# A change to a kernel

A Trainium2 kernel in raw Bass. Each change is traced through the code before it is run; then its result is given, and at the end why.

## The inputs

From the reference program:

~~~python
D_MODEL = 1024
BATCH = 1
SEQ = 512
DEPTH = 1
HEAD_DIM = 64
ATT_WIDTH = D_MODEL // 2
RWKV_WIDTH = D_MODEL - ATT_WIDTH
ATT_HEADS = ATT_WIDTH // HEAD_DIM
RWKV_HEADS = RWKV_WIDTH // HEAD_DIM
MIX_WIDTH = ATT_WIDTH + RWKV_WIDTH
DILATED_PATTERNS = ((128, 1), (512, 4), (2048, 16))
DECAY_LORA = 64
AAA_LORA = 64
GATE_LORA = 128
SHIFT_WIDTH = 3 * RWKV_WIDTH + DECAY_LORA + AAA_LORA + GATE_LORA
IN_WIDTH = 3 * ATT_WIDTH + SHIFT_WIDTH
PEER_N_KEYS = 128
PEER_N_EXPERTS = PEER_N_KEYS * PEER_N_KEYS
PEER_HEADS = 8
PEER_KEY_DIM = 256
PEER_TOPK = 16
PEER_TOKEN_BLOCK = 128
NORM_EPS = 1e-6
LNX_EPS = 64e-5
MASK_VALUE = -1e30
RET_W = 3 * D_MODEL // 8
RET_HEADS = RET_W // HEAD_DIM
HGRN_W = 3 * D_MODEL // 8
HGRN_HEADS = HGRN_W // HEAD_DIM
HGRN_DK = HEAD_DIM
GLA_W = D_MODEL // 4
GLA_HEADS = GLA_W // HEAD_DIM
GLA_DK = HEAD_DIM // 2
GLA_QK = GLA_HEADS * GLA_DK
GLA_GATE_RANK = 16
GLA_TAU = 16.0
D_MIX = RET_W + HGRN_W + GLA_W
CHUNK = 64
ROPE_BASE = 10000.0
def setup_inputs(seed=0):
    out = dict(first_inputs(seed))
    for name, value in second_inputs(seed + 1).items():
        if name != "x":
            out[name + "_2"] = value
    return out
def setup_inputs(seed=0):
    import zlib
    import numpy as np
    out = dict(_drawn_inputs(seed))
    spreads = {}
    factors = {'norm1_g': 4.017,
     'q_norm_g': 8.0,
     'k_norm_g': 8.0,
     'w_decay_up': 6.894,
     'k_k': 3.93,
     'k_a': 3.237,
     'lnx_g': 8.0,
     'lnx_b': 8.0,
     'norm2_g': 8.0,
     'peer_w_query': 3.061,
     'peer_sub_keys1': 3.006,
     'peer_sub_keys2': 3.229,
     'peer_u': 3.38,
     'peer_v': 3.004,
     'norm_mix_2': 5.812,
     'norm_ffn_2': 6.405,
     'ret_norm_2': 8.0,
     'hgrn_norm_2': 8.0,
     'gla_ba_2': 8.0,
     'gla_norm_2': 8.0,
     'router_group_b_2': 8.0,
     'router_expert_b_2': 34.868,
     'norm_final_2': 8.861}
    for name, (base, spread) in spreads.items():
        noise = np.random.default_rng([zlib.crc32(name.encode()), seed]).standard_normal(out[name].shape)
        drawn = base * np.exp(spread * noise) if base else spread * noise
        out[name] = jnp.asarray(drawn.astype(out[name].dtype))
    for name, factor in factors.items():
        out[name] = (out[name] * factor).astype(out[name].dtype)
    return out
~~~

## The kernel

This version passes the check below. Parts that the changes do not touch are left out, as marked.

~~~python
from contextlib import ExitStack
import math
import numpy as np
import concourse.bass as bass
from concourse import mybir
ALU = mybir.AluOpType
ACT = mybir.ActivationFunctionType
AX = mybir.AxisListType
F32 = mybir.dt.float32
I32 = mybir.dt.int32
U32 = mybir.dt.uint32
P = 128
S = 512
TT = S // P
D = 1024
KD = D // P
HD = 64
# ... lines 18 to 20 left out
N_EXPERTS, N_GROUPS, PER_GROUP, D_EXPERT = 32, 4, 8, 256
# ... lines 22 to 24 left out
MOE_RING = 3
# ... lines 26 to 37 left out
def constant_tables():
# ... lines 39 to 51 left out
    dist = np.abs(tq - t)
    count = sum(((dist % d == 0) & (dist <= w // 2)).astype(np.float32) for w, d in ((128, 1), (512, 4), (2048, 16)))
# ... lines 54 to 79 left out
class Core:
    def __init__(self, nc, dram, ctx):
        self.nc, self.dram, self.ctx = nc, dram, ctx
        self.names = {}
        self.bank = [ctx.enter_context(nc.psum_tensor(f"bank{i}", [P, S], F32)) for i in range(8)]
    def sb(self, name, shape, dt=F32, ctx=None):
        n = self.names[name] = self.names.get(name, 0) + 1
        name = name if n == 1 else f"{name}_{n}"
        return (ctx or self.ctx).enter_context(self.nc.sbuf_tensor(name, shape, dt))
    def sems(self, ctx, *names):
        found = [ctx.enter_context(self.nc.semaphore(n)) for n in names]
        self.clear(found)
        return found if len(found) > 1 else found[0]
# ... lines 93 to 95 left out
            def _(sp):
                for s in sems:
                    sp.sem_clear(s)
    def col(self, name, i=0, n=1):
        at = VEC_AT[name][0]
        return self.vec[:, at + i:at + i + n] if isinstance(i, int) else self.vec[:, bass.ds(i + at, n)]
# ... lines 102 to 114 left out
class WeightRing:
    def __init__(self, core, items):
        self.core, self.items, self.issued = core, items, 0
        self.slots = core.sb("weight_slots", [P, RING, KD * S])
        self.loaded = [core.ctx.enter_context(core.nc.semaphore(f"weight_loaded{i}")) for i in range(RING)]
# ... lines 120 to 136 left out
def stage_load(core):
    nc = core.nc
    core.x = core.sb("x", [P, KD, S])
    core.vec = core.sb("vec", [P, NVEC])
    core.ident = core.sb("ident", [P, P])
    core.ones = core.sb("ones", [P, P])
    core.headones = core.sb("headones", [P, P])
    core.cond = core.sb("cond", [P, 2 * KD])
    core.mod = core.sb("mod", [P, 12 * KD])
    core.gain = core.sb("gain", [P, 4 * KD])
    n_rows = -(-(MOE_TILES + MOE_RING) * MOE_T // P) * P
    core.dispatched = nc.dram_tensor("dispatched", (n_rows, D), F32, kind="Internal").ap()
    core.answered = nc.dram_tensor("answered", (MOE_TILES * MOE_T, D), F32, kind="Internal").ap()
    with ExitStack() as st:
        in_loaded = core.sems(st, "in_loaded")
        with nc.Block() as block:
            @block.sync
            def _(sp):
                sp.dma_start(core.vec[:, :], core.dram["vec"]).then_inc(in_loaded, 16)
                core.ring.load(sp, RING)
            @block.scalar
            def _(act):
                act.dma_start(core.x[:, :, :], core.dram["xT"].rearrange("(k p) t -> p k t", p=P)).then_inc(in_loaded, 16)
                act.dma_start(core.ident[:, :], core.dram["ident"]).then_inc(in_loaded, 16)
                act.dma_start(core.ones[:, :], core.dram["ones"]).then_inc(in_loaded, 16)
                act.dma_start(core.headones[:, :], core.dram["headones"]).then_inc(in_loaded, 16)
                act.wait_ge(in_loaded, 80)
                act.activation(core.cond[:, :], core.vec[:, 0:2 * KD], ACT.Silu)
def stage_modulation(core, b, first):
    nc, ring = core.nc, core.ring
    n_items = 12
    with ExitStack() as st:
        acc = core.sb("mod_acc", [P, 2, 2, S], ctx=st)
        weighed, summed, mod_added = core.sems(st, "weighed", "summed", "mod_added")
        out = core.bank[0]
        mod = core.mod[:, 48 * b:48 * b + 48]
        with nc.Block() as block:
            @block.sync
            def _(sp):
                ring.load(sp, first + n_items + RING)
            @block.tensor
            def _(pe):
                for i in range(n_items):
                    pe.wait_ge(ring.used, first + i + 1)
                    for f in range(4):
                        for odd in range(2):
                            mm = pe.matmul(out[:, 4 * i + f:4 * i + f + 1], acc[:, i % 2, odd, f * P:f * P + P],
                                           core.ones[:, 0:1], start=odd == 0, stop=odd == 1)
                    mm.then_inc(summed, 1)
            @block.vector
            def _(dve):
                for i in range(n_items):
                    ring.arrived(dve, first + i)
                    w = ring.view(first + i)
                    if i >= 2:
                        dve.wait_ge(summed, i - 1)
# ... lines 193 to 201 left out
                dve.wait_ge(summed, n_items)
                dve.tensor_tensor(mod, out[:, 0:48], core.col("ada_b" if b == 0 else "b_ada_2", 0, 48),
# ... lines 204 to 206 left out
                for j in range(2):
                    dve.scalar_tensor_tensor(out=core.gain[:, (2 * b + j) * KD:(2 * b + j + 1) * KD],
                                             in0=mod[:, 8 + 24 * j:16 + 24 * j], scalar=1.0, in1=core.col(g[j], 0, 8),
                                             op0=ALU.add, op1=ALU.mult)
def stage_norm(core, out, gain, shift):
    nc, x, total = core.nc, core.x, core.bank[0]
    with ExitStack() as st:
        rms = core.sb("rms", [P, S], ctx=st)
        squared, summed, rooted, scaled, shifted = core.sems(
            st, "squared", "summed", "rooted", "scaled", "shifted")
        with nc.Block() as block:
            @block.scalar
            def _(act):
                for k in range(KD):
                    act.activation(out[:, k, :], x[:, k, :], ACT.Square).then_inc(squared, 1)
                act.wait_ge(summed, 1)
                act.activation(rms[:, :], total[:, :], ACT.Sqrt, scale=1.0 / D, bias=1e-6).then_inc(rooted, 1)
                if shift is not None:
                    for k in range(KD):
                        act.wait_ge(scaled, k + 2)
                        act.activation(out[:, k, :], out[:, k, :], ACT.Identity, bias=shift[:, k:k + 1]).then_inc(shifted, 1)
            @block.tensor
            def _(pe):
                for k in range(KD):
                    pe.wait_ge(squared, k + 1)
                    mm = pe.matmul(total[:, :], core.ones[:, :], out[:, k, :], start=k == 0, stop=k == KD - 1)
                mm.then_inc(summed, 1)
            @block.vector
            def _(dve):
                dve.wait_ge(rooted, 1)
                dve.reciprocal(rms[:, :], rms[:, :]).then_inc(scaled, 1)
                dve.wait_ge(scaled, 1)
                for k in range(KD):
                    dve.scalar_tensor_tensor(out=out[:, k, :], in0=x[:, k, :], scalar=gain[:, k:k + 1], in1=rms[:, :],
                                             op0=ALU.mult, op1=ALU.mult).then_inc(scaled, 1)
def stage_project(core, first, plan, rhs, only_dve=False):
    nc, ring = core.nc, core.ring
    units = []
    for i, (kind, evac) in enumerate(plan):
        n = ring.items[first + i].shape[1]
# ... lines 247 to 253 left out
    with ExitStack() as st:
        bank_full, act_emptied, dve_emptied = core.sems(st, "bank_full", "act_emptied", "dve_emptied")
        def evacuate(eng, parity, emptied):
            for u, (_, kind, f, rows, width, evac) in enumerate(units):
                if only_dve and parity or not only_dve and u % 2 == parity:
                    eng.wait_ge(bank_full, u + 1)
                    evac(eng, core.bank[u % NB][0:rows, 0:width], f).then_inc(emptied, 1)
        with nc.Block() as block:
            @block.sync
            def _(sp):
                ring.load(sp, first + len(plan) + RING)
            @block.tensor
            def _(pe):
                for u, (i, kind, f, rows, width, _) in enumerate(units):
                    ring.arrived(pe, first + i)
# ... lines 269 to 273 left out
                    w = ring.view(first + i)
# ... lines 275 to 280 left out
                    mm.then_inc(bank_full, 1)
                    if u + 1 == len(units) or units[u + 1][0] != i:
                        pe.wait_ge(bank_full, u + 1)
                        pe.sem_inc(ring.used, 1)
            @block.scalar
            def _(act):
                evacuate(act, 0, act_emptied)
            @block.vector
            def _(dve):
                evacuate(dve, 1, dve_emptied)
def copy_to(dest):
    def evac(eng, psum, f):
        d = dest(f)
        if eng.engine == mybir.EngineType.Activation:
            return eng.activation(d, psum, ACT.Copy)
        return eng.tensor_copy(d, psum)
    return evac
def stage_attention(core, qk, v, att):
    nc = core.nc
    with ExitStack() as st:
# ... lines 301 to 311 stand in the diff
        top = core.sb("top", [P, 8], ctx=st)
# ... lines 313 to 322 stand in the diff
            def _(sp):
                sp.dma_start(dist[:, :, :], core.dram["dist"]).then_inc(tables, 16)
                sp.dma_start(count[:, :, :], core.dram["count"]).then_inc(tables, 16)
                sp.dma_start(slopes[:, :], core.dram["slopes"]).then_inc(tables, 16)
                rows = core.dispatched.rearrange("(n p) d -> p n d", p=P)
                for n in range(0, rows.shape[1], KD // 2):
# ... lines 329 to 338 stand in the diff
            core.clear(sems)
# ... lines 340 to 379 stand in the diff
                        pe.wait_ge(copied, 4 * h + 4)
# ... lines 381 to 437 stand in the diff
                sp.wait_ge(slots_filled, 16 * n_fills)
def inputs_to_dram(inputs):
    a = {k: np.asarray(v) for k, v in inputs.items()}
    cols = []
    for name, n in VEC_COLS:
        flat = a[name].reshape(-1)
        if name in ("q_norm_g", "k_norm_g"):
            flat = np.tile(flat, 2)
        cols.append(flat.reshape(n, P).T)
    rows = lambda name: a[name][0]
    dram = {"vec": np.concatenate(cols, 1), "xT": a["x"][0].T, "positions": a["positions_2"]}
    for name, src in (("ada_w", "ada_w"), ("ada_w2", "w_ada_2"), ("w_in", "w_in"), ("w_in2", "w_in_2"), ("w_out", "w_out"),
                      ("w_out2", "w_out_2"), ("w_query", "peer_w_query"), ("g_up", "g_up"), ("wa2", "gla_wa2_2")):
        dram[name] = rows(src)
# ... lines 452 to 464 left out
        core = Core(nc, dram, ctx)
# ... lines 466 to 468 left out
        core.ring = WeightRing(core, cuts(dram["ada_w"], [512] * 12) + cuts(dram["ada_w2"], [512] * 12)
                               + cuts(dram["w_in"], IN1) + cuts(dram["w_out"], [512] * 2)
                               + cuts(dram["w_query"], [512] * 4) + cuts(dram["w_in2"], IN2)
                               + cuts(dram["w_out2"], [512] * 2))
# ... lines 473 to 479 left out
        with nc.Block() as block:
            @block.sync
            def _(sp):
                for i in range(max(0, ring.issued - RING), ring.issued):
                    ring.arrived(sp, i)
def first_block(core, first):
    nc = core.nc
    mixed = core.mixed = core.sb("mixed", [P, KD, S])
    with ExitStack() as st:
        zr = core.sb("zr", [P, 14, S], ctx=st)
        with ExitStack() as s2:
            qk = core.sb("qk", [P, KD, S], ctx=s2)
            v = core.sb("v", [P, TT, S], ctx=s2)
            h = mixed
# ... lines 494 to 510 stand in the diff
                ring.load(sp, first + 4 + RING)
            @block.tensor
            def _(pe):
                for u in range(N):
                    ring.arrived(pe, first + u // 4)
                    if u >= 6:
                        pe.wait_ge(emptied, u - 5)
                    w = ring.view(first + u // 4)
                    for k in range(KD):
                        mm = pe.matmul(core.bank[u % 6][:, :], w[:, k, (u % 4) * P:(u % 4) * P + P], h[:, k, :],
                                       start=k == 0, stop=k == KD - 1)
                    mm.then_inc(bank_full, 1)
# ... lines 523 to 532 stand in the diff
            def _(dve):
# ... lines 534 to 540 stand in the diff
                                             in1=zr[:, u, 1:S], op0=ALU.mult, op1=ALU.add).then_inc(left, 1)
                    dve.wait_ge(left, u + 1)
                    dve.scalar_tensor_tensor(out=zr[:, u, 0:S - 1], in0=ps[:, 1:S], scalar=core.col("mu_next", u),
                                             in1=zr[:, u, 0:S - 1], op0=ALU.mult, op1=ALU.add).then_inc(emptied, 1)
def stage_rwkv(core, zr, mixed):
    nc = core.nc
    R, K, V = 0, 4, 8
    with ExitStack() as st:
        sig = core.sb("decay_sig", [P, 8, S], ctx=st)
        a = core.sb("a", [P, 8, S], ctx=st)
        kk = core.sb("kk", [P, 4, S], ctx=st)
        sel = core.sb("rwkv_cols", [P, 4, 6], ctx=st)
        restart = core.sb("restart", [P, S], ctx=st)
        stage_rwkv_inputs(core, zr, sig, a, kk, sel, restart)
        for rev in range(2):
            stage_rwkv_scan(core, zr, sig, a, kk, sel, restart, mixed, rev)
        stage_rwkv_output(core, zr, a, sel, mixed)
def stage_rwkv_inputs(core, zr, sig, a, kk, sel, restart):
    nc = core.nc
    with ExitStack() as st:
        lora = core.sb("lora", [P, 2 * S], ctx=st)
        low = core.sb("low", [HD, S], ctx=st)
        sq = core.sb("kk_sq", [P, 2, S], ctx=st)
        loaded, squashed, bank_full, emptied, made, squared, kk_full, clamped, rooted, inverted = core.sems(
            st, "lora_loaded", "squashed", "bank_full", "emptied", "kk_made", "squared", "kk_full", "clamped", "rooted", "inverted")
        UNITS = [(d, f, which) for d in range(2) for f in range(4) for which in range(2)]
        with nc.Block() as block:
            @block.sync
            def _(sp):
                sp.dma_start(lora[0:HD, :], core.dram["decay_up"]).then_inc(loaded, 16)
                sp.dma_start(lora[HD:P, :], core.dram["a_up"]).then_inc(loaded, 16)
                sp.dma_start(restart[:, :], core.dram["restart"]).then_inc(loaded, 16)
                sp.wait_ge(loaded, 48)
            @block.scalar
            def _(act):
                act.activation(low[:, :], zr[0:HD, 12, :], ACT.Tanh).then_inc(squashed, 1)
                for u, (d, f, which) in enumerate(UNITS):
                    act.wait_ge(bank_full, u + 1)
                    dest, bias = (sig, "w_decay0") if which == 0 else (a, "a_gate0")
                    act.activation(dest[:, 4 * d + f, :], core.bank[u % 6][:, :], ACT.Sigmoid,
                                   bias=core.col(bias, 4 * d + f)).then_inc(emptied, 1)
                for f in range(4):
                    act.wait_ge(made, f + 1)
                    if f >= 2:
                        act.wait_ge(inverted, 2 * f - 2)
                    act.activation(sq[:, f % 2, :], kk[:, f, :], ACT.Square).then_inc(squared, 1)
                    act.wait_ge(clamped, f + 1)
                    act.activation(sq[:, f % 2, :], sq[:, f % 2, :], ACT.Sqrt).then_inc(rooted, 1)
            @block.tensor
            def _(pe):
                pe.wait_ge(loaded, 48)
                pe.wait_ge(squashed, 1)
                for u, (d, f, which) in enumerate(UNITS):
                    if u >= 6:
                        pe.wait_ge(emptied, u - 5)
                    w = lora[HD * which:HD * which + HD, d * S + f * P:d * S + f * P + P]
                    rhs = low[:, :] if which == 0 else zr[HD:P, 12, :]
                    pe.matmul(core.bank[u % 6][:, :], w, rhs, start=True, stop=True).then_inc(bank_full, 1)
                for f in range(4):
                    pe.wait_ge(squared, f + 1)
                    pe.matmul(core.bank[6 + f % 2][:, :], core.headones[:, :], sq[:, f % 2, :], start=True, stop=True).then_inc(kk_full, 1)
            @block.vector
            def _(dve):
                for f in range(4):
                    dve.tensor_scalar(kk[:, f, :], zr[:, 4 + f, :], core.col("k_k", f), None, ALU.mult).then_inc(made, 1)
                for i, name in ((0, "k_a"), (3, "r_k"), (4, "lnx_g"), (5, "lnx_b")):
                    dve.tensor_copy(sel[:, :, i], core.col(name, 0, 4))
                dve.tensor_scalar(sel[:, :, 1], core.col("k_a", 0, 4), -1.0, 1.0, ALU.mult, ALU.add)
                dve.tensor_scalar(sel[:, :, 2], core.col("k_a", 0, 4), 0.5, None, ALU.mult)
                for f in range(4):
                    dve.wait_ge(kk_full, f + 1)
                    dve.tensor_scalar(sq[:, f % 2, :], core.bank[6 + f % 2][:, :], 1e-12, None, ALU.max).then_inc(clamped, 1)
                    dve.wait_ge(rooted, f + 1)
                    dve.reciprocal(sq[:, f % 2, :], sq[:, f % 2, :]).then_inc(inverted, 1)
                    dve.wait_ge(inverted, 2 * f + 1)
                    dve.tensor_tensor(kk[:, f, :], kk[:, f, :], sq[:, f % 2, :], ALU.mult).then_inc(inverted, 1)
def stage_rwkv_scan(core, zr, sig, a, kk, sel, restart, mixed, rev):
    nc, bank = core.nc, core.bank
# ... lines 619 to 622 left out
    with ExitStack() as st:
# ... lines 624 to 645 left out
        names = ("rwkv_tables", "summed", "raised", "v_staged", "ops_dve", "ops_pool", "turned", "turn_copied", "cols_staged",
                 "filled0", "filled1", "evac0", "evac1", "copied0", "copied1", "unit0", "unit1", "state0", "state1", "y_stored")
        sems = core.sems(st, *names)
        (tables, summed, raised, v_staged, ops_dve, ops_pool, turned, turn_copied, cols_staged,
         f0, f1, d0, d1, a0, a1, u0, u1, s0, s1, y_stored) = sems
        filled, evac, copied, unit, stated = [f0, f1], [d0, d1], [a0, a1], [u0, u1], [s0, s1]
# ... lines 652 to 661 left out
            def _(sp):
                sp.dma_start(masks[:, :, :], core.dram["rw_rev" if rev else "rw_fwd"]).then_inc(tables, 16)
                sp.wait_ge(tables, 16)
        with nc.Fori(0, 4) as f:
            core.clear(sems)
            row = lambda t, first: t[:, bass.ds(f + first, 1), :].rearrange("p a t -> p (a t)")
            with nc.Block() as block:
                @block.vector
                def _(dve):
                    dve.tensor_copy(cols[:, :], row(sel, 0)).then_inc(cols_staged, 1)
                    dve.tensor_tensor_scan(e1, restart[:, :], row(sig, 4 * rev), 0.0, ALU.mult, ALU.add).then_inc(summed, 1)
                    dve.wait_ge(summed, 1)
                    dve.tensor_copy(total[:, :], e1[:, P - 1:S:P]).then_inc(summed, 1)
                    dve.wait_ge(summed, 2)
                    dve.scalar_tensor_tensor(out=four(e1), in0=repeat(total[:, :], P), scalar=-0.5, in1=four(e1),
                                             op0=ALU.mult, op1=ALU.add).then_inc(summed, 1)
                    dve.wait_ge(summed, 3)
                    dve.tensor_tensor(e2, e1, row(sig, 4 * rev), ALU.subtract).then_inc(summed, 1)
                    dve.tensor_tensor(step[:, 0:TT - 1], total[:, 0:TT - 1], total[:, 1:TT], ALU.add).then_inc(summed, 1)
                    dve.wait_ge(cols_staged, 1)
                    dve.tensor_scalar(kappa, row(a, 4 * rev), cols[:, 0:1], cols[:, 1:2], ALU.mult, ALU.add).then_inc(summed, 1)
                    dve.wait_ge(summed, 6)
                    dve.tensor_tensor(kappa, kappa, row(zr, K), ALU.mult).then_inc(summed, 1)
                    dve.wait_ge(raised, 2)
                    dve.scalar_tensor_tensor(out=alpha, in0=row(kk, 0), scalar=-1.0, in1=p_prev, op0=ALU.mult, op1=ALU.mult).then_inc(ops_dve, 1)
                    dve.wait_ge(ops_pool, 1)
                    dve.wait_ge(raised, 3)
                    dve.tensor_tensor(beta, beta, p_inv, ALU.mult).then_inc(ops_dve, 1)
                    dve.wait_ge(summed, 7)
# ... lines 691 to 711 left out
                    for n, i in enumerate(order):
# ... lines 713 to 719 left out
                        for h in range(2):
                            r = slice(HD * h, HD * h + HD)
# ... lines 722 to 864 left out
def stage_rwkv_output(core, zr, a, sel, mixed):
    nc, bank = core.nc, core.bank
    with ExitStack() as st:
# ... lines 868 to 871 left out
        sq = core.sb("y_sq", [P, S], ctx=st)
        bonus = core.sb("bonus", [P, S], ctx=st)
        cols = core.sb("out_cols", [P, 6], ctx=st)
        sems = core.sems(st, "g_loaded", "cols_staged", "gate_staged", "y_summed", "centred", "squared", "sq_summed", "rooted",
                         "inverted", "normed", "rates", "weighed", "b_summed", "bonused", "added", "gated", "stored")
# ... lines 877 to 880 left out
            def _(sp):
                sp.dma_start(g_up[:, :], core.dram["g_up"]).then_inc(g_loaded, 16)
                sp.wait_ge(g_loaded, 16)
            @block.scalar
            def _(act):
                act.activation(gate_in[:, :], zr[:, 13, :], ACT.Sigmoid)
# ... lines 887 to 891 left out
                def _(pe):
                    pe.matmul(bank[0][:, :], core.headones[:, :], row(mixed, 4), start=True, stop=True).then_inc(y_summed, 1)
                    pe.wait_ge(gate_staged, 1)
                    pe.matmul(bank[3][:, :], g_w[:, :], gate_in[:, :], start=True, stop=True).then_inc(gated, 1)
                    pe.wait_ge(squared, 1)
                    pe.matmul(bank[1][:, :], core.headones[:, :], sq[:, :], start=True, stop=True).then_inc(sq_summed, 1)
                    pe.wait_ge(weighed, 4)
                    pe.matmul(bank[2][:, :], core.headones[:, :], bonus[:, :], start=True, stop=True).then_inc(b_summed, 1)
                @block.gpsimd
                def _(pool):
                    pool.tensor_tensor(bonus[:, :], row(a, 0), row(a, 4), ALU.add).then_inc(rates, 1)
                    pool.tensor_copy(g_w[:, :], g_up[:, bass.ds(f * P, P)]).then_inc(gate_staged, 1)
                @block.scalar
                def _(act):
                    act.wait_ge(centred, 1)
                    act.activation(sq[:, :], yc[:, :], ACT.Square).then_inc(squared, 1)
                    act.wait_ge(sq_summed, 1)
                    act.activation(sq[:, :], bank[1][:, :], ACT.Sqrt, scale=1.0 / HD, bias=64e-5).then_inc(rooted, 1)
# ... lines 910 to 962 left out
def stage_peer_scores(core, q, h2, sc, hN):
    nc, bank = core.nc, core.bank
    with ExitStack() as st:
        keys = core.sb("peer_keys", [P, 2 * N_KEYS], ctx=st)
        keys_loaded, bank_full, act_emptied, dve_emptied = core.sems(st, "keys_loaded", "bank_full", "act_emptied", "dve_emptied")
# ... lines 968 to 977 left out
            def _(sp):
                sp.dma_start(keys[:, :], core.dram["keys"]).then_inc(keys_loaded, 16)
                sp.wait_ge(keys_loaded, 16)
# ... lines 981 to 996 left out
            def _(act):
                for u in range(0, len(units), 2):
                    act.wait_ge(bank_full, u + 1)
                    act.activation(dest(units[u]), bank[u % 6][:, :], ACT.Copy).then_inc(act_emptied, 1)
            @block.vector
            def _(dve):
                for u in range(1, len(units), 2):
                    dve.wait_ge(bank_full, u + 1)
                    dve.tensor_copy(dest(units[u]), bank[u % 6][:, :]).then_inc(dve_emptied, 1)
def stage_peer_topk(core, sc, scratch, idx, gates):
# ... lines 1007 to 1009 left out
    with ExitStack() as st:
# ... lines 1011 to 1024 left out
        sems = core.sems(st, "iota_loaded", "row_staged", "topk_step", "shifted", "raised")
        iota_loaded, row_staged, topk_step, shifted, raised = sems
        with nc.Block() as block:
            @block.sync
            def _(sp):
                sp.dma_start(iota[:, :], core.dram["iota16"]).then_inc(iota_loaded, 16)
                sp.wait_ge(iota_loaded, 16)
        heads = lambda ap: ap.rearrange("p (h k) -> p h k", h=PEER_HEADS)
        with nc.Fori(0, TT) as i:
            core.clear(sems)
            with nc.Block() as block:
                @block.gpsimd
                def _(pool):
                    pool.tensor_copy(row[:, :, :].rearrange("p r n -> p (r n)"),
                                     sc[:, bass.ds(i, 1), :, :].rearrange("p a r n -> p (a r n)")).then_inc(row_staged, 1)
                @block.scalar
                def _(act):
                    act.wait_ge(shifted, 1)
                    act.activation(best[:, :, :], best[:, :, :], ACT.Exp).then_inc(raised, 1)
                @block.vector
                def _(dve):
# ... lines 1046 to 1068 left out
                    flat = pos[:, :, :].rearrange("p h k -> p (h k)")
# ... lines 1070 to 1091 left out
    nc, bank, x = core.nc, core.bank, core.x
# ... lines 1093 to 1206 left out
def flat(ap):
    return ap.rearrange("p a t -> p (a t)")
class HeadTail:
    NAMES = ("o_full", "o_copied", "o_squared", "o_summed", "o_rooted", "o_inverted", "o_scaled", "gate_raised", "o_stored")
    def __init__(self, core, st, scratch=None):
        self.core = core
        if scratch is None:
            scratch = core.sb("head_scratch", [P, 3, S], ctx=st)
        self.o, self.sq, self.gate = [scratch[:, i, :] for i in range(3)]
        self.gain = core.sb("head_gain", [P, 1], ctx=st)
        self.sems = core.sems(st, *self.NAMES)
# ... lines 1218 to 1246 left out
def stage_retention(core, zt, v, mixed):
    nc, bank = core.nc, core.bank
    with ExitStack() as st:
# ... lines 1250 to 1255 left out
        vs = core.sb("v_pair2", [P, TT, P], ctx=st)
        score = core.sb("ret_score", [P, 2, TT, S], ctx=st)
        stage_rotary(core, cos, sin, decay, rot)
        tail = HeadTail(core, st)
        sems = core.sems(st, "turned", "cos_done", "sin_done", "rotated", "v_staged", "scored", "decayed")
        turned, cos_done, sin_done, rotated, v_staged, scored, decayed = sems
        o_full = tail.sems[0]
        UNITS = [(h, j) for h in range(2) for j in range(TT)]
# ... lines 1264 to 1267 left out
                def _(pool):
                    for w in range(2):
                        pool.tensor_tensor(qr[:, w, :], flat(zt[:, bass.ds(i + 3 * w, 1), :]), cos[:, :], ALU.mult).then_inc(cos_done, 1)
                    pool.tensor_copy(vs[:, :, :], v[:, :, bass.ds(i * P, P)]).then_inc(v_staged, 1)
                @block.scalar
                def _(act):
                    tail.on_scalar(act, 0, bank[4:6], zt[:, bass.ds(i + 6, 1), :], core.col("ret_norm_2", i))
# ... lines 1275 to 1323 left out
            def _(sp):
                sp.dma_start(pos[:, :], core.dram["positions"].rearrange("a t -> (a t)").partition_broadcast(P)).then_inc(loaded, 16)
                sp.dma_start(freq[:, :], core.dram["inv_freq"]).then_inc(loaded, 16)
                sp.dma_start(decay[:, :, :], core.dram["ret_decay"]).then_inc(loaded, 16)
                sp.dma_start(rot[:, :], core.dram["rot"]).then_inc(loaded, 16)
                sp.wait_ge(loaded, 64)
# ... lines 1330 to 1344 left out
            def _(act):
                act.wait_ge(reduced, 1)
                act.activation(cos[:, :], cos[:, :], ACT.Sin).then_inc(done, 1)
                act.activation(sin[:, :], sin[:, :], ACT.Sin).then_inc(done, 1)
def stage_recurrence_inputs(core, zg, logs, keys):
    nc, bank = core.nc, core.bank
# ... lines 1351 to 1362 left out
            def _(sp):
                sp.dma_start(wa2[:, :], core.dram["wa2"]).then_inc(loaded, 16)
                sp.wait_ge(loaded, 16)
            @block.tensor
            def _(pe):
                pe.wait_ge(loaded, 16)
                pe.matmul(bank[0][:, :], wa2[:, :], zg[0:16, 13, :], start=True, stop=True).then_inc(u_full, 1)
# ... lines 1370 to 1416 left out
def stage_recurrence(core, turns, heads, source, values, gate, gain, mixed, base, scratch):
    nc, bank = core.nc, core.bank
# ... lines 1419 to 1421 left out
    with ExitStack() as st:
# ... lines 1423 to 1434 left out
        vs = core.sb("rec_v", [P, TT, heads * HD], ctx=st)
        score = core.sb("rec_score", [P, heads, TT, S], ctx=st)
# ... lines 1437 to 1439 left out
        sems = core.sems(st, *names)
# ... lines 1441 to 1445 left out
            def _(sp):
                sp.dma_start(halves[:, :, :], core.dram["halves"]).then_inc(tables, 16)
                sp.dma_start(restart[:, :], core.dram["restart"]).then_inc(tables, 16)
                sp.wait_ge(tables, 32)
        tl = lambda ap, i: ap[:, i * P:i * P + P]
        def turn(i):
# ... lines 1452 to 1589 left out
def stage_route(core, h, hN, place, weight, expert_row):
    nc, bank = core.nc, core.bank
    NR = N_GROUPS + N_EXPERTS
    with ExitStack() as st:
# ... lines 1594 to 1599 left out
        top = core.sb("group_top", [P, TT], ctx=st)
# ... lines 1601 to 1614 left out
        count = core.sb("expert_count", [P, N_EXPERTS], ctx=st)
# ... lines 1616 to 1622 left out
        loaded, scored, h_turned, h_copied, step_sem, g_shifted, g_raised, e_shifted, e_raised, chosen_done, ranked = core.sems(
# ... lines 1624 to 1628 left out
            def _(sp):
                sp.dma_start(w[:, :, :], core.dram["router_w"].rearrange("(k p) n -> p k n", p=P)).then_inc(loaded, 16)
                sp.dma_start(b[:, :], core.dram["router_b"].rearrange("a n -> (a n)").partition_broadcast(P)).then_inc(loaded, 16)
                sp.dma_start(iota[:, :], core.dram["iota16"]).then_inc(loaded, 16)
                sp.dma_start(earlier[:, :], core.dram["earlier"]).then_inc(loaded, 16)
                sp.dma_start(table[:, :], core.dram["dispatch"]).then_inc(loaded, 16)
                sp.wait_ge(loaded, 80)
# ... lines 1636 to 1747 left out
                def _(pool):
                    pool.tensor_copy(spot[:, :, :, 0], place[:, :, :]).then_inc(spotted, 1)
                    pool.wait_ge(spotted, 1)
                    for i in range(TT):
                        for j in range(2):
                            pool.indirect_dma_start(core.dispatched, bass.IndirectOffsetOnAxis(spot[:, i, j, :], 0),
                                                    hN[:, i, :], None).then_inc(dispatched, 16)
                    pool.wait_ge(dispatched, 2 * TT * 16)
        stage_experts(core, expert_row)
        stage_combine(core, place, weight)
def stage_experts(core, expert_row):
    nc, bank, T = core.nc, core.bank, MOE_T
# ... lines 1760 to 1762 left out
    with ExitStack() as st:
# ... lines 1764 to 1778 left out
        stored = [core.ctx.enter_context(nc.semaphore(f"tile_stored{s}")) for s in range(MOE_RING)]
# ... lines 1780 to 1782 left out
            def _(dve):
                dve.sem_inc(y_full, MOE_RING)
                dve.sem_inc(y_copied, 2)
                for s in range(MOE_RING):
                    dve.sem_inc(stored[s], 16)
        with nc.Block() as block:
# ... lines 1789 to 1814 left out
            def _(pe):
                def turn(s):
                    for k in range(KD):
                        mm = pe.transpose(turned_bank[k // HALF][:, (k % HALF) * T:(k % HALF + 1) * T], tokens[:, s, k * P:(k + 1) * P],
                                          core.ident[0:T, 0:T])
                    mm.then_inc(tile_turned, 1)
# ... lines 1821 to 1869 left out
    nc, bank, x = core.nc, core.bank, core.x
# ... lines 1871 to 1879 left out
            def _(pool):
                pool.tensor_copy(spot[:, :, :, 0], place[:, :, :]).then_inc(spotted, 1)
                pool.wait_ge(spotted, 1)
                for i in range(TT):
                    for j in range(2):
                        pool.indirect_dma_start(rows[:, i, j, :], None, core.answered,
                                                bass.IndirectOffsetOnAxis(spot[:, i, j, :], 0)).then_inc(arrived[i], 16)
# ... lines 1887 to 1911 left out
def stage_output(core, buf, out):
    nc = core.nc
    stage_norm(core, buf, core.col("norm_final_2", 0, 8), None)
    stored = core.sems(core.ctx, "stored")
    with nc.Block() as block:
        @block.sync
        def _(sp):
            sp.dma_start(out.rearrange("(k p) t -> p k t", p=P), buf[:, :, :]).then_inc(stored, 16)
            sp.wait_ge(stored, 16)
# ... lines 1921 to 1930 left out
~~~

## The check

Each version is built for the chip and then run in the instruction-level simulator with its race detector on. The run must end, and the outputs must be finite and agree with the reference within bounds. A version can fail by a data race, a semaphore race, a deadlock, NaN or inf, wrong values, a read of memory that it has not written, or a refusal by the build. The simulator fills memory that was never written with NaN and refuses most reads of bytes that still belong to an earlier tile.

## Change 1, to the kernel above

~~~diff
--- before.py
+++ after.py
@@ -301,11 +301,9 @@
         dist = core.sb("dist", [P, TT, S], ctx=st)
         count = core.sb("count", [P, TT, S], ctx=st)
         slopes = core.sb("slopes", [P, 8], ctx=st)
-        gains = core.sb("qk_gains", [P, 2], ctx=st)
-        sq = core.sb("qk_sq", [P, 2, S], ctx=st)
         qn = core.sb("qk_n", [P, 2, S], ctx=st)
         vs = core.sb("v_pair", [P, TT, P], ctx=st)
-        score = core.sb("score", [P, 2, S], ctx=st)
+        score = core.sb("score", [P, 4, S], ctx=st)
         prob = core.sb("prob", [P, 2, S], ctx=st)
         diag = core.sb("diag", [P, 2, P], ctx=st)
         slope = core.sb("slope", [P, 2], ctx=st)
@@ -313,10 +311,10 @@
         den = core.sb("den", [P, 8], ctx=st)
         probT = core.sb("probT", [P, 2, TT, S], ctx=st)
         tables, slots_filled = core.sems(st, "att_tables", "slots_filled")
-        names = ("squared", "summed", "rooted", "inverted", "normed", "v_staged", "scored", "biased", "topped",
+        names = ("qk_staged", "v_staged", "slope_staged", "scored", "biased", "topped",
                  "raised", "counted", "inverse", "scaled", "turned", "copied", "mixed", "stored")
         sems = core.sems(st, *names)
-        (squared, summed, rooted, inverted, normed, v_staged, scored, biased, topped, raised, counted, inverse,
+        (qk_staged, v_staged, slope_staged, scored, biased, topped, raised, counted, inverse,
          scaled, turned, copied, mixed, stored) = sems
         with nc.Block() as block:
             @block.sync
@@ -329,10 +327,6 @@
                     m = min(KD // 2, rows.shape[1] - n)
                     sp.dma_start(rows[:, n:n + m, :], core.x[:, 0:2 * m, :].rearrange("p k t -> p (k t)").rearrange("p (n d) -> p n d", d=D)).then_inc(slots_filled, 16)
                 sp.wait_ge(tables, 48)
-            @block.vector
-            def _(dve):
-                dve.tensor_scalar(gains[:, 0:1], core.col("q_norm_g"), HD ** -0.5, None, ALU.mult)
-                dve.tensor_copy(gains[:, 1:2], core.col("k_norm_g"))
         n_fills = -(-(core.dispatched.shape[0] // P) // (KD // 2))
         UNITS = [(h, i) for h in range(2) for i in range(TT)]
         with nc.Fori(0, 4) as pair:
@@ -340,40 +334,42 @@
             with nc.Block() as block:
                 @block.gpsimd
                 def _(pool):
+                    for j in range(2):
+                        pool.tensor_copy(qn[:, j, :], flat(qk[:, bass.ds(pair + 4 * j, 1), :])).then_inc(qk_staged, 1)
                     pool.tensor_copy(vs[:, :, :], v[:, :, bass.ds(pair * P, P)]).then_inc(v_staged, 1)
-                def copy_turned(act, u):
-                    h, i = UNITS[u]
-                    act.wait_ge(turned, u + 1)
-                    act.activation(probT[:, h, :, i * P:i * P + P],
-                                   core.bank[2 + u % 2][:, :].rearrange("p (j t) -> p j t", j=TT), ACT.Copy).then_inc(copied, 1)
                 @block.scalar
                 def _(act):
-                    for j in range(2):
-                        act.activation(sq[:, j, :], qk[:, bass.ds(4 * j + pair, 1), :], ACT.Square).then_inc(squared, 1)
-                    for j in range(2):
-                        act.wait_ge(summed, j + 1)
-                        act.activation(sq[:, j, :], core.bank[j][:, :], ACT.Sqrt, scale=1.0 / HD, bias=1e-6).then_inc(rooted, 1)
+                    def copy_turned(u):
+                        h, i = UNITS[u]
+                        act.wait_ge(turned, u + 1)
+                        act.activation(probT[:, h, :, i * P:i * P + P],
+                                       core.bank[4 + u % 2][:, :].rearrange("p (j t) -> p j t", j=TT), ACT.Copy).then_inc(copied, 1)
                     for u, (h, i) in enumerate(UNITS):
                         act.wait_ge(topped, u + 1)
-                        act.activation(score[:, u % 2, :], score[:, u % 2, :], ACT.Exp, bias=top[:, u:u + 1]).then_inc(raised, 1)
-                        if u >= 1:
-                            copy_turned(act, u - 1)
-                    copy_turned(act, 7)
+                        act.activation(score[:, u % 4, :], score[:, u % 4, :], ACT.Exp, bias=top[:, u:u + 1]).then_inc(raised, 1)
+                        if u >= 2:
+                            copy_turned(u - 2)
+                    copy_turned(6)
+                    copy_turned(7)
                     for h in range(2):
                         act.wait_ge(mixed, h + 1)
                         r = slice(HD * h, HD * h + HD)
-                        act.activation(att[r, bass.ds(pair, 1), :], core.bank[4 + h][r, :], ACT.Copy).then_inc(stored, 1)
+                        act.activation(att[r, bass.ds(pair, 1), :], core.bank[6 + h][r, :], ACT.Copy).then_inc(stored, 1)
                 @block.tensor
                 def _(pe):
-                    for j in range(2):
-                        pe.wait_ge(squared, j + 1)
-                        pe.matmul(core.bank[j][:, :], core.headones[:, :], sq[:, j, :], start=True, stop=True).then_inc(summed, 1)
+                    def scores(u):
+                        h, i = UNITS[u]
+                        if u >= 4:
+                            pe.wait_ge(biased, u - 3)
+                        r = slice(HD * h, HD * h + HD)
+                        pe.matmul(core.bank[u % 4][:, :], qn[r, 0, i * P:i * P + P], qn[r, 1, :],
+                                  start=True, stop=True).then_inc(scored, 1)
                     def turn(u):
                         pe.wait_ge(scaled, u + 1)
                         if u >= 2:
                             pe.wait_ge(copied, u - 1)
                         for j in range(TT):
-                            mm = pe.matmul(core.bank[2 + u % 2][:, j * P:j * P + P], prob[:, u % 2, j * P:j * P + P],
+                            mm = pe.matmul(core.bank[4 + u % 2][:, j * P:j * P + P], prob[:, u % 2, j * P:j * P + P],
                                            diag[:, u % 2, :], start=True, stop=True)
                         mm.then_inc(turned, 1)
                     def mix(h):
@@ -381,57 +377,49 @@
                         pe.wait_ge(v_staged, 1)
                         r = slice(HD * h, HD * h + HD)
                         for j in range(TT):
-                            mm = pe.matmul(core.bank[4 + h][r, :], vs[:, j, r], probT[:, h, j, :],
+                            mm = pe.matmul(core.bank[6 + h][r, :], vs[:, j, r], probT[:, h, j, :],
                                            start=j == 0, stop=j == TT - 1)
                         mm.then_inc(mixed, 1)
-                    pe.wait_ge(normed, 2)
-                    for u, (h, i) in enumerate(UNITS):
-                        if u >= 2:
-                            pe.wait_ge(biased, u - 1)
-                        r = slice(HD * h, HD * h + HD)
-                        pe.matmul(core.bank[u % 2][:, :], qn[r, 0, i * P:i * P + P], qn[r, 1, :],
-                                  start=True, stop=True).then_inc(scored, 1)
-                        if u >= 1:
-                            turn(u - 1)
+                    pe.wait_ge(qk_staged, 2)
+                    for u in range(3):
+                        scores(u)
+                    for u in range(8):
+                        if u + 3 < 8:
+                            scores(u + 3)
+                        turn(u)
                         if u == 5:
                             mix(0)
-                    turn(7)
                     mix(1)
                 @block.vector
                 def _(dve):
-                    dve.tensor_copy(slope[:, :], slopes[:, bass.ds(pair * 2, 2)]).then_inc(inverted, 1)
-                    for j in range(2):
-                        dve.wait_ge(rooted, j + 1)
-                        dve.reciprocal(sq[:, j, :], sq[:, j, :]).then_inc(inverted, 1)
-                        dve.wait_ge(inverted, j + 2)
-                        dve.scalar_tensor_tensor(out=qn[:, j, :], in0=qk[:, bass.ds(4 * j + pair, 1), :].rearrange("p a t -> p (a t)"),
-                                                 scalar=gains[:, j:j + 1], in1=sq[:, j, :],
-                                                 op0=ALU.mult, op1=ALU.mult).then_inc(normed, 1)
+                    dve.tensor_copy(slope[:, :], slopes[:, bass.ds(pair * 2, 2)]).then_inc(slope_staged, 1)
+                    dve.wait_ge(slope_staged, 1)
                     def bias_and_top(u):
                         h, i = UNITS[u]
                         dve.wait_ge(scored, u + 1)
-                        if u >= 2:
-                            dve.wait_ge(counted, u - 1)
-                        dve.scalar_tensor_tensor(out=score[:, u % 2, :], in0=dist[:, i, :], scalar=slope[:, h:h + 1],
-                                                 in1=core.bank[u % 2][:, :], op0=ALU.mult, op1=ALU.add).then_inc(biased, 1)
+                        if u >= 4:
+                            dve.wait_ge(counted, u - 3)
+                        dve.scalar_tensor_tensor(out=score[:, u % 4, :], in0=dist[:, i, :], scalar=slope[:, h:h + 1],
+                                                 in1=core.bank[u % 4][:, :], op0=ALU.mult, op1=ALU.add).then_inc(biased, 1)
                         dve.wait_ge(biased, u + 1)
-                        dve.tensor_reduce(top[:, u:u + 1], score[:, u % 2, :], AX.X, ALU.max, negate=True).then_inc(topped, 1)
+                        dve.tensor_reduce(top[:, u:u + 1], score[:, u % 4, :], AX.X, ALU.max, negate=True).then_inc(topped, 1)
                     def weigh(u):
                         h, i = UNITS[u]
                         dve.wait_ge(raised, u + 1)
                         if u >= 2:
                             dve.wait_ge(turned, u - 1)
-                        dve.scalar_tensor_tensor(out=prob[:, u % 2, :], in0=score[:, u % 2, :], scalar=1.0, in1=count[:, i, :],
+                        dve.scalar_tensor_tensor(out=prob[:, u % 2, :], in0=score[:, u % 4, :], scalar=1.0, in1=count[:, i, :],
                                                  op0=ALU.mult, op1=ALU.mult, accum_out=den[:, u:u + 1]).then_inc(counted, 1)
                         dve.wait_ge(counted, u + 1)
                         dve.reciprocal(den[:, u:u + 1], den[:, u:u + 1]).then_inc(inverse, 1)
                         dve.wait_ge(inverse, u + 1)
                         dve.tensor_scalar(diag[:, u % 2, :], core.ident[:, :], den[:, u:u + 1], None, ALU.mult).then_inc(scaled, 1)
+                    bias_and_top(0)
+                    bias_and_top(1)
                     for u in range(8):
-                        bias_and_top(u)
-                        if u >= 1:
-                            weigh(u - 1)
-                    weigh(7)
+                        if u + 2 < 8:
+                            bias_and_top(u + 2)
+                        weigh(u)
         with nc.Block() as block:
             @block.sync
             def _(sp):
@@ -494,17 +482,22 @@
             stage_norm(core, h, core.gain[:, 0:8], core.mod[:, 0:8])
             stage_project(core, first, [("T", [copy_to(lambda f: qk[:, f, :])] * 4), ("T", [copy_to(lambda f: qk[:, 4 + f, :])] * 4),
                                         ("N", copy_to(lambda t: v[:, t, :]))], h)
-            stage_shifted(core, first + 3, h, zr)
+            stage_shifted(core, first + 3, h, zr, qk)
             stage_attention(core, qk, v, mixed)
         stage_rwkv(core, zr, mixed)
     stage_residual(core, first + 7, mixed, core.mod[:, 16:24])
     stage_peer(core, first + 9, mixed)
-def stage_shifted(core, first, h, zr):
+def stage_shifted(core, first, h, zr, qk):
     nc, ring = core.nc, core.ring
     N = 14
     with ExitStack() as st:
         stay = core.sb("stay", [P, N], ctx=st)
-        stay_ready, bank_full, stayed, left, emptied = core.sems(st, "stay_ready", "bank_full", "stayed", "left", "emptied")
+        gains = core.sb("qk_gains", [P, 2], ctx=st)
+        sq = core.sb("qk_sq", [P, 2, S], ctx=st)
+        stay_ready, gains_ready, bank_full, stayed, left, emptied = core.sems(
+            st, "stay_ready", "gains_ready", "bank_full", "stayed", "left", "emptied")
+        squared, summed, rooted, inverted, normed = core.sems(st, "squared", "summed", "rooted", "inverted", "normed")
+        NQ = 8
         with nc.Block() as block:
             @block.sync
             def _(sp):
@@ -523,10 +516,28 @@
                     if u % 4 == 3 or u == N - 1:
                         pe.wait_ge(bank_full, u + 1)
                         pe.sem_inc(ring.used, 1)
+                    if u < NQ:
+                        pe.wait_ge(squared, u + 1)
+                        if u >= 2:
+                            pe.wait_ge(rooted, u - 1)
+                        pe.matmul(core.bank[6 + u % 2][:, :], core.headones[:, :], sq[:, u % 2, :], start=True, stop=True).then_inc(summed, 1)
             @block.scalar
             def _(act):
+                def square(j):
+                    if j >= 2:
+                        act.wait_ge(normed, j - 1)
+                    act.activation(sq[:, j % 2, :], qk[:, j, :], ACT.Square).then_inc(squared, 1)
+                def root(j):
+                    act.wait_ge(summed, j + 1)
+                    act.activation(sq[:, j % 2, :], core.bank[6 + j % 2][:, :], ACT.Sqrt, scale=1.0 / HD, bias=1e-6).then_inc(rooted, 1)
                 act.wait_ge(stay_ready, 2)
+                square(0)
+                square(1)
                 for u in range(N):
+                    if 1 <= u <= NQ:
+                        root(u - 1)
+                    if 3 <= u < NQ + 1:
+                        square(u - 1)
                     act.wait_ge(bank_full, u + 1)
                     act.activation(zr[:, u, :], core.bank[u % 6][:, :], ACT.Copy, scale=stay[:, u:u + 1]).then_inc(stayed, 1)
             @block.vector
@@ -534,7 +545,18 @@
                 dve.tensor_tensor(stay[:, :], core.col("mu_prev", 0, N), core.col("mu_next", 0, N), ALU.add).then_inc(stay_ready, 1)
                 dve.wait_ge(stay_ready, 1)
                 dve.tensor_scalar(stay[:, :], stay[:, :], -1.0, 1.0, ALU.mult, ALU.add).then_inc(stay_ready, 1)
+                dve.tensor_scalar(gains[:, 0:1], core.col("q_norm_g"), HD ** -0.5, None, ALU.mult).then_inc(gains_ready, 1)
+                dve.tensor_copy(gains[:, 1:2], core.col("k_norm_g")).then_inc(gains_ready, 1)
+                dve.wait_ge(gains_ready, 2)
+                def normalise(j):
+                    dve.wait_ge(rooted, j + 1)
+                    dve.reciprocal(sq[:, j % 2, :], sq[:, j % 2, :]).then_inc(inverted, 1)
+                    dve.wait_ge(inverted, j + 1)
+                    dve.scalar_tensor_tensor(out=qk[:, j, :], in0=qk[:, j, :], scalar=gains[:, j // 4:j // 4 + 1], in1=sq[:, j % 2, :],
+                                             op0=ALU.mult, op1=ALU.mult).then_inc(normed, 1)
                 for u in range(N):
+                    if 1 <= u <= NQ:
+                        normalise(u - 1)
                     ps = core.bank[u % 6]
                     dve.wait_ge(stayed, u + 1)
                     dve.scalar_tensor_tensor(out=zr[:, u, 1:S], in0=ps[:, 0:S - 1], scalar=core.col("mu_prev", u),
~~~

### Trace

1. Hunks, in order.
   - Hunk 1 (attention allocations): drops `gains` and `sq`, and widens `score` from 2 to 4 rows.
   - Hunk 2 (attention names): drops `squared`, `summed`, `rooted`, `inverted`, `normed`; adds `qk_staged`, `slope_staged`.
   - Hunk 3: drops the vector block that wrote `gains`.
   - Hunk 4: Pool copies two qk rows into `qn`. ACT loses square and root, and `copy_turned` lags by two units on banks 4-5. PE gets `scores(u)` on banks 0-3, turn on banks 4-5.
   - Hunk 5: mix on banks 6-7, scores three ahead; DVE biases two ahead.
   - Hunk 6: `stage_shifted` takes `qk`; adds `gains`, `sq` and six semaphores.
   - Hunk 7 (PE in shifted): a headones matmul into bank 6 + u%2 for u < 8.
   - Hunk 8 (ACT in shifted): `square(j)` and `root(j)` inside the u loop.
   - Hunk 9 (DVE in shifted): gains and `normalise(j)`.

2. Space. Attention loses `sq` (4096 bytes) and `gains` (8 bytes) and gains 2 rows of `score` (4096 bytes), so it shrinks by 8 bytes. `stage_shifted` gains 4096 + 8 bytes, but there `dist`, `count` and `probT` are not allocated; those alone take 32 KiB in attention beside the same `zr`, `qk`, `v`. Growth is harmless.

3. `stage_shifted` runs before attention, so its waits are met first. PE, trip by trip:
   - u=0: main matmuls into bank 0, `bank_full` 1. Then `pe.wait_ge(squared, 1)`, matmul into bank 6, `summed` 1.
   - u=1: bank 1, `bank_full` 2; waits squared 2; bank 7; `summed` 2.
   - u=2: bank 2, `bank_full` 3; waits `squared` 3 and `rooted` 1; bank 6; `summed` 3.
   - u=3: bank 3, `bank_full` 4; ring release; waits `squared` 4, `rooted` 2.

4. ACT, trip by trip. After `act.wait_ge(stay_ready, 2)` it runs `square(0)` and `square(1)`, so `squared` is 2.
   - u=0: waits `bank_full` 1, writes zr row 0.
   - u=1: `root(0)` waits `summed` 1, met by PE's u=0; `rooted` 1. No square, as 3 <= 1 is false. Waits `bank_full` 2.
   - u=2: `root(1)` waits `summed` 2, met; `rooted` 2. No square. Waits `bank_full` 3, met by PE's u=2 main matmuls.
   - u=3: the first statement is `if 1 <= u <= NQ: root(u - 1)`, so `root(2)` runs and issues `act.wait_ge(summed, 3)`. Only afterwards does `if 3 <= u < NQ + 1: square(u - 1)` run `square(2)`.

5. Question: can `summed` reach 3 before `square(2)`? The third `summed` increment belongs to PE's u=2 headones matmul, placed after `pe.wait_ge(squared, u + 1)`, that is `squared` >= 3. The increments of `squared` are all in `square`, called only on ACT; two have happened. The third sits behind the wait of `root(2)` on ACT's own stream. Each engine has one instruction stream and runs its waits in program order, so ACT waits for PE and PE waits for ACT.

6. Might another increment break the cycle? `summed` here is incremented only by the bank 6/7 matmul, and `squared` only by the Square activation. `core.sems(st, "squared", "summed", ...)` clears them at the start. The line order is the same for each middle trip: `root(j)` and `square(j)` both fall in trip u = j+1, root first, for j=2..7. The printed hunk shows the whole ACT loop body in consecutive lines, so no omitted line moves the square.

7. DVE at that point: gains are written, `gains_ready` reaches 2; `normalise(0)` waits `rooted` 1, met, and `normed` 1; `normalise(1)` similarly, `normed` 2. In trip u=2 it waits `stayed` 3, met. In trip u=3 `normalise(2)` waits `rooted` 3 and stops there. DVE holds nothing that PE's `squared` wait needs.

8. Does a race come before the stall? `square(0)` and `square(1)` read qk rows written in the previous block, which has ended. PE reads sq row 0 after `squared` 1; root(0) overwrites it after `summed` 1; DVE takes its reciprocal after `rooted` 1 and multiplies after `inverted` 1. DVE's in-place write of qk row 0 comes after `rooted` 1, whose activation follows a `summed` wait that needed `squared` 1, so ACT's read of the row is finished. The gains are read after `gains_ready` 2. Bank 6 is written by PE, then read by ACT after `summed` 1; its second write, which would need `rooted` 1, never comes. Rows 0 and 1 show no unordered pair.

9. Operands. Square and Sqrt are ACT functions already in use with SBUF and PSUM inputs; the headones matmul is 512 fp32 columns, one full bank. `scalar_tensor_tensor` reads two SBUF tensors and a [P,1] scalar, all from partition 0. Nothing here asks for a refusal. In attention, Pool copies SBUF to SBUF only, the two qk rows through the module-level `flat`.

10. Attention, briefly. PE's `scores(0..2)` fill banks 0-2; trip 0 adds `scores(3)`; trip 1's `scores(4)` waits `biased` 1. DVE's `bias_and_top(4)` in trip 2 waits `counted` 1, set by `weigh(0)`. `turn(2)` waits `copied` 1, which ACT gives after Exp of unit 2, needing `topped` 3 from DVE's trip 0. `weigh(2)` waits `turned` 1. After `turn(5)`, `mix(0)` waits `copied` 4, given after Exp of unit 5, which needs `topped` 6 from DVE's trip 3. At the end `copy_turned(6)` and `(7)` wait for `turned` 7 and 8, after which `mix(1)` needs `copied` 8. No cycle appears there, and banks 0-3, 4-5 and 6-7 stay apart.

11. Weighing. The one fault found is the cycle in `stage_shifted`: ACT in trip 3 waits for `summed` 3, PE in trip 2 waits for `squared` 3, and the only instruction giving the third `squared` lies behind ACT's wait. It depends on no timing and is met in the first block before attention begins. The forecast is a hang.

Verdict before the run: it deadlocks (chance of passing: 2 in 100).

### Result

The version deadlocked.

~~~text
DeadlockException: Deadlock detected!
simulate(): machine quiescent with 29 timeline(s) still parked — deadlock:
  core 0 I-1204: parked on SemWait { wait: SyncWait { sync_type: semaphore, id: 103, ant_name: Some("weight_used"), wait_mode: sem_ge_imm, wait_value: Some(28), wait_reg: None }, receive_overhead_ns: 0 }
  core 0 I-1245: parked on SemWait { wait: SyncWait { sync_type: semaphore, id: 125, ant_name: Some("squared"), wait_mode: sem_ge_imm, wait_value: Some(3), wait_reg: None }, receive_overhead_ns: 12 }
  core 0 I-1393: parked on SemWait { wait: SyncWait { sync_type: semaphore, id: 126, ant_name: Some("summed"), wait_mode: sem_ge_imm, wait_value: Some(3), wait_reg: None }, receive_overhead_ns: 8 }
[cut]
~~~

## Trying a fix

Step 5 of the trace holds: I-1393, parked on `summed` 3, is the wait of `root(2)`, and I-1245, parked on `squared` 3, is the tensor engine's wait at u=2. I-1204, `weight_used` 28, is the ring load held up behind them; the message is then cut.

~~~diff
--- before.py
+++ after.py
@@ -535,8 +535,8 @@
                 square(1)
                 for u in range(N):
+                    if 3 <= u < NQ + 1:
+                        square(u - 1)
                     if 1 <= u <= NQ:
                         root(u - 1)
-                    if 3 <= u < NQ + 1:
-                        square(u - 1)
                     act.wait_ge(bank_full, u + 1)
                     act.activation(zr[:, u, :], core.bank[u % 6][:, :], ACT.Copy, scale=stay[:, u:u + 1]).then_inc(stayed, 1)
~~~

`square(u - 1)` now waits only for `normed` u-2, which the vector engine gives in its trip u-2 from a root already taken. It then supplies the `squared` count that the matmul behind `root(u - 1)` needs. The `normed` wait also protects the reused `sq` row. No counts or space change. The remaining risk is attention, which the stall hid; its printed waits show no cycle or unordered reuse, so a pass is likely. Chance of passing: 90 in 100.

The patched version passed the check.

The run confirms that squaring before rooting clears the stall and that the attention rewrite passes beside it (the patched version was not run on a chip). The patch cures the fault. That `weight_used` is "the ring load held up behind them" rests on left-out lines of the ring. No other printed place needs mending.

## Why change 1 failed

The deciding rule, that each engine's stream runs its waits in order, comes from the code and the message. Before the change, the attention block issued both squares in one loop ahead of both roots, so no root's wait stood before the square that it needed. The Trainium skill's page on debugging hangs names unsatisfiable semaphore waits as a cause of kernel hangs, so a chip would hang too (not run).

The trace in hindsight. Steps 4 and 5 decided it and hold. Step 6 closed the escape by another increment, and rightly placed `root(j)` and `square(j)` in the same trip for j = 2 to 7. Step 1 miscounts the hunks: the diff has eight, not nine, since the tensor and scalar parts it calls hunks 7 and 8 are one hunk. That does not touch the argument.

The failing run settles that the stall comes in `stage_shifted`. It says nothing by itself about the attention rewrite, which it never reached; step 10 found no cycle there, and the patched version, which keeps those lines, passed. The forecast of the hang did not rest on left-out lines.

To carry over. When work is software-pipelined into an existing loop across several engines, write out for each engine which trip issues step j of each stage, and check that the producer of a value stands before that same engine's wait for the result computed from it.
